# A change to a kernel

A Trainium2 kernel in Tile for eight cores. Each change is traced through the code before it is run; then its result is given, and at the end why.

## The inputs

From the reference program:

~~~python
D_MODEL = 1024
BATCH = 1
SEQ = 256
DEPTH = 2
ATT_HEADS = 8
ATT_HEAD_DIM = 64
ATT_WIDTH = ATT_HEADS * ATT_HEAD_DIM
MOBA_BLOCK = 256
MOBA_TOPK = 3
MOBA_Q_CHUNK = 32
RET_HEADS = 4
RET_HEAD_DIM = 128
RET_WIDTH = RET_HEADS * RET_HEAD_DIM
RET_CHUNK = 128
ROPE_BASE = 10000.0
IN_PROJ_WIDTH = 3 * ATT_WIDTH + 4 * RET_WIDTH
D_FF = 2816
N_EXPERTS = 8
TOP_K = 2
EXPERT_D_FF = 2816
MOE_GROUP = 128
EPS = 1e-6
kernel_name = "hymba_moba_retnet_moe_adaln"
_drawn_inputs = setup_float32
def setup_float32(seed: int = 0) -> dict:
    key = jax.random.key(0)
    ks = jax.random.split(key, 20)
    n_dense = (DEPTH + 1) // 2
    n_moe = DEPTH // 2
    D = D_MODEL
    def nrm(k, shape, scale):
        return jax.random.normal(k, shape, jnp.float32) * scale
    return {
        "x": nrm(ks[0], (BATCH, SEQ, D), 1.0),
        "c": nrm(ks[1], (BATCH, D), 1.0),
        "norm_mix_g": 1.0 + nrm(ks[2], (DEPTH, D), 0.05),
        "norm_ffn_g": 1.0 + nrm(ks[3], (DEPTH, D), 0.05),
        "ada_w": nrm(ks[4], (DEPTH, D, 6 * D), 0.5 * D ** -0.5),
        "ada_b": nrm(ks[5], (DEPTH, 6 * D), 0.02),
        "w_in": nrm(ks[6], (DEPTH, D, IN_PROJ_WIDTH), D ** -0.5),
        "w_out": nrm(ks[7], (DEPTH, ATT_WIDTH + RET_WIDTH, D), (ATT_WIDTH + RET_WIDTH) ** -0.5),
        "att_out_g": 1.0 + nrm(ks[8], (DEPTH, ATT_WIDTH), 0.05),
        "ret_out_g": 1.0 + nrm(ks[9], (DEPTH, RET_WIDTH), 0.05),
        "ffn_w_gate": nrm(ks[10], (n_dense, D, D_FF), D ** -0.5),
        "ffn_w_up": nrm(ks[11], (n_dense, D, D_FF), D ** -0.5),
        "ffn_w_down": nrm(ks[12], (n_dense, D_FF, D), D_FF ** -0.5),
        "router_w": nrm(ks[13], (n_moe, D, N_EXPERTS), D ** -0.5),
        "moe_w_gate": nrm(ks[14], (n_moe, N_EXPERTS, D, EXPERT_D_FF), D ** -0.5),
        "moe_w_up": nrm(ks[15], (n_moe, N_EXPERTS, D, EXPERT_D_FF), D ** -0.5),
        "moe_w_down": nrm(ks[16], (n_moe, N_EXPERTS, EXPERT_D_FF, D), EXPERT_D_FF ** -0.5),
        "final_norm_g": 1.0 + nrm(ks[17], (D,), 0.05),
    }
def setup_float32(seed=0):
    import zlib
    import numpy as np
    out = dict(_drawn_inputs(seed))
    spreads = {}
    factors = {'ret_out_g': 3.415, 'att_out_g': 3.289, 'norm_ffn_g': 3.251}
    for name, (base, spread) in spreads.items():
        noise = np.random.default_rng([zlib.crc32(name.encode()), seed]).standard_normal(out[name].shape)
        drawn = base * np.exp(spread * noise) if base else spread * noise
        out[name] = __import__('jax').numpy.asarray(drawn.astype(out[name].dtype))
    for name, factor in factors.items():
        out[name] = (out[name] * factor).astype(out[name].dtype)
    return out
def setup_inputs():
    return {k: jnp.asarray(v).astype(jnp.bfloat16) for k, v in setup_float32(0).items()}
~~~

## The kernel

This version passes the check below. Parts that the changes do not touch are left out, as marked.

~~~python
import contextlib
import ml_dtypes
import numpy as np
import concourse.bass as bass
import concourse.tile as tile
from concourse import mybir
BF = mybir.dt.bfloat16
F32 = mybir.dt.float32
U32 = mybir.dt.uint32
ALU = mybir.AluOpType
ACT = mybir.ActivationFunctionType
AX = mybir.AxisListType
ALL = ("core_a", "core_b", "hbm")
# ... lines 14 to 20 stand in the diff
        "c": (None, ALL),
        "ada_w": (None, ALL, None),
        "att_out_g": (None, ALL),
        "ret_out_g": (None, ALL),
# ... lines 25 to 31 left out
def _consts():
    bf = ml_dtypes.bfloat16
    p = np.arange(128)
    ident = np.eye(128)
    rot = np.zeros((128, 128))
# ... lines 37 to 41 left out
    ones = np.ones((128, 128))
# ... lines 43 to 45 left out
    blk[64:, 64:] = 1.0 / 128.0
    cmask = np.where(p[None, :] <= p[:, None], 0.0, -1e30)
    freq = 10000.0 ** (-np.arange(64, dtype=np.float64) / 64)
# ... lines 49 to 55 stand in the diff
    lg = np.log(1.0 - 2.0 ** (-5.0 - np.arange(4)))
    dec = np.zeros((8, 128, 256))
    for r in range(8):
        for t in range(2):
# ... lines 60 to 67 stand in the diff
    nc = tc.nc
    out = outs[0]
    first_np, mats_np, dec_np, fcon_np = _consts()
    first_d = nc.inline_tensor(first_np, name="c_first")
    mats_d = nc.inline_tensor(mats_np, name="c_mats")
    dec_d = nc.inline_tensor(dec_np, name="c_dec")
    fcon_d = nc.inline_tensor(fcon_np, name="c_fcon")
    V, S, T, P = nc.vector, nc.scalar, nc.tensor, nc.gpsimd
    ld = nc.sync.dma_start
    ENG = mybir.EngineType
    pid = nc.sync.partition_id()
    half = pid >> 1
    with contextlib.ExitStack() as es:
        cp = es.enter_context(tc.tile_pool(name="cp", bufs=1))
        wp = es.enter_context(tc.tile_pool(name="wp", bufs=1))
        pp = es.enter_context(tc.psum_pool(name="pp", bufs=8))
        es1 = es.enter_context(contextlib.ExitStack())
        tp = es1.enter_context(tc.tile_pool(name="tp", bufs=1))
# ... lines 86 to 89 left out
        def after(b, a):
            dep(b, a, mybir.DependencyClass.NoSync)
        def ps(dt=F32, w=512):
            return pp.tile([128, w if dt == F32 else 1024], dt, tag="ps", name="ps")
        queue = []
        def release(inst, n):
            last = None
            for _ in range(n):
                if not queue:
                    return
                d = queue.pop(0)()
                if inst is not None:
                    dep(d, inst, mybir.DependencyClass.Sync)
                if last is not None:
                    after(d, last)
                last = d
        gu = cp.tile([128, 16, 8, 352], BF, name="gu")
        wd = cp.tile([128, 8, 3, 1024], BF, name="wd")
        guf = gu[:].rearrange("p e k c -> p e (k c)")
        ada = [[guf[:, 15 - 3 * l - j, 0:2048] for j in range(3)] for l in range(2)]
        fg, fu = gu[:, 9], gu[:, 8]
        fd = wd[:, 7]
        rows = cp.tile([128, 128], BF, name="rows")
        rows2 = cp.tile([16, 128], BF, name="rows2")
# ... lines 114 to 120 stand in the diff
                ("ga", 64, 3072, 1), ("va", 64, 1024, 1), ("vr", 64, 2560, 1)]
        def add_w_in(l):
            w = wp.tile([128, 8, 576], BF, tag="w_in", name="w_in")
            wdr = ins["w_in"][l].rearrange("(k p) c -> p k c", p=128)
            o = 0
            for nm, n, base, kind in SEGS:
                off = (half * 128 if kind == 2 else pid * 64) + base
                queue.append(lambda o=o, n=n, off=off: ld(out=w[:, :, o:o + n], in_=wdr[:, :, bass.ds(off, n)]))
                o += n
            return w
        def add_w_out(l):
            w = wp.tile([128, 8, 1024], BF, tag="w_out", name="w_out")
# ... lines 133 to 138 left out
        def add_expert(dst_g, dst_u, dst_d, g, u, d):
            queue.append(lambda: ld(out=dst_g, in_=g.rearrange("(k p) c -> p k c", p=128)))
            queue.append(lambda: ld(out=dst_u, in_=u.rearrange("(k p) c -> p k c", p=128)))
            queue.append(lambda: ld(out=dst_d[:, 0:2, :], in_=d[0:256, :].rearrange("(k p) c -> p k c", p=128)))
            queue.append(lambda: ld(out=dst_d[0:96, 2, :], in_=d[256:352, :]))
        def add_ada(l, j):
# ... lines 145 to 164 stand in the diff
        add_expert(fg, fu, fd, ins["ffn_w_gate"][0], ins["ffn_w_up"][0], ins["ffn_w_down"][0])
        queue.append(lambda: ld(out=fcon[:], in_=fcon_d[:, :]))
        queue.append(lambda: ld(out=wr[:], in_=ins["router_w"][0].rearrange("(k p) e -> p k e", p=128)))
        for j in range(3):
            add_ada(1, j)
        ident = first[:, 0:128]
        mean1024 = first[:, 128:256]
        rot = mats[:, 0:128]
        cos = mats[:, 128:384]
        sin = mats[:, 384:640]
        cmask = mats[:, 640:768]
        blk = mats[:, 768:896]
        ustr = mats[:, 896:1024]
        ones = mats[:, 1024:1152]
        iota64 = mats[:, 1152:1216]
# ... lines 180 to 193 stand in the diff
        V.tensor_scalar(cs[:], cs2[:], 0.5, None, op0=ALU.mult)
        pt = ps(BF)
# ... lines 196 to 209 stand in the diff
                T.matmul(pm[:, j - j0:j - j0 + 1], lhsT=ada[l][j // 16][:, (j % 16) * 128:(j % 16) * 128 + 128],
                         rhs=cs[:], start=True, stop=True)
            return pm
        mod = cp.tile([128, 2, 48], F32, name="mod")
        modf = mod[:].rearrange("p l j -> p (l j)")
        scl = cp.tile([128, 4, 8], F32, name="scl")
        def exchanges(*items):
            with tc.collective(replica_groups=G8, shared_outs=[i[0] for i in items], sems=len(items)) as cc:
                incs = [cc.remote_dma_broadcast_einops(d, s_, remote_sem=r, **kw)
                        for (d, s_, kw), r in zip(items, cc.sems)]
                for (d, s_, kw), r, inc in zip(items, cc.sems, incs):
                    cc.wait_inc(r, inc, acquire=[d])
        def exchange(dst, src, **kw):
            exchanges((dst, src, kw))
        GATHER = dict(repeat="R p f -> S p R f")
        A2A = dict(rearrange="R p S f -> S p R f")
# ... lines 226 to 229 left out
        class Mod:
# ... lines 231 to 236 left out
            def part(self):
                pm = mod_part(self.l, self.j0, self.j1)
                self.inst = V.tensor_copy(self.a[:], pm[:, 0:self.n])
            def item(self):
                return (self.r[:], self.a[:], GATHER)
# ... lines 242 to 245 left out
        m00, m01, m1 = Mod(0, 0, 16), Mod(0, 16, 48), Mod(1, 0, 48)
# ... lines 247 to 252 left out
        pt = ps(BF)
# ... lines 254 to 256 left out
        def bc(ap):
            return ap.unsqueeze(2).to_broadcast([128, 8, 32])
        def bk(ap):
            return ap.unsqueeze(1).to_broadcast([ap.shape[0], 8, 32])
        epst = cp.tile([128, 1], F32, name="epst")
# ... lines 262 to 273 stand in the diff
            pr = ps()
            for k in range(8):
                T.matmul(pr[:, 0:32], lhsT=mean1024, rhs=sq[:, k, :], start=k == 0, stop=k == 7)
            rs = tp.tile([128, 32], F32, tag="rs", name="rs", bufs=2)
            return rs, rsqrt(rs[:], pr[:, 0:32], epst[:])
        def norm_own(l, i, f32=False):
# ... lines 280 to 286 stand in the diff
                V.tensor_tensor(xa[:], xa[:], bc(mod[:, l, 24 * i:24 * i + 8]), op=ALU.add)
                return xa, V.tensor_copy(ho[:], xa[:]), ho
            return xa, V.tensor_tensor(ho[:], xa[:], bc(mod[:, l, 24 * i:24 * i + 8]), op=ALU.add), ho
        def norm_gather(l, i, n):
            _, inst, ho = norm_own(l, i)
            hT = tp.tile([128, 8, 8, 32], BF, tag="hT", name="hT")
            exchanges(*[(hT[:, 4 * h:4 * h + 4], ho[:, 4 * h:4 * h + 4, :], dict(repeat="R p k t -> S p k R t"))
                        for h in range(2)])
            release(inst, n)
# ... lines 296 to 389 stand in the diff
                exchanges(item)
                release(i2, n2)
            sq = tp.tile([128, 8, 32], BF, tag="sq", name="sq")
            V.tensor_tensor(sq[:], ot[:, :, 0, :], ot[:, :, 0, :], op=ALU.mult)
# ... lines 394 to 398 left out
            pr = ps()
# ... lines 400 to 410 left out
            po = ps()
            for m in range(8):
                for r in range(8):
                    T.matmul(po[:, 32 * m:32 * m + 32], lhsT=w_out[:, r, 128 * m:128 * m + 128], rhs=on[:, r, :],
                             start=r == 0, stop=r == 7)
            add_residual(po, mod[:, l, 16:24])
        def add_residual(po, g):
# ... lines 418 to 424 stand in the diff
        act = tp.tile([128, 3, 256], BF, name="fact")
        for f, n in ((0, 128), (1, 128), (2, 96)):
            pgt, put = ps(), ps()
            for pj, w in ((pgt, fg), (put, fu)):
                for k in range(8):
                    T.matmul(pj[0:n, 0:256], lhsT=w[:, k, 128 * f:128 * f + n], rhs=hT[:, k, :, :],
                             start=k == 0, stop=k == 7)
            t1 = tp.tile([128, 256], F32, tag="tg", name="sg")
# ... lines 433 to 439 stand in the diff
            pd = ps()
            for f, n in ((0, 128), (1, 128), (2, 96)):
                T.matmul(pd[:, 0:256], lhsT=fd[0:n, f, 128 * m:128 * m + 128], rhs=act[0:n, f, :],
                         start=f == 0, stop=f == 2)
            cpy = S.copy if m % 2 else V.tensor_copy
            i2 = cpy(pay[:, m // 4, :, m % 4, :], pd[:, 0:256].rearrange("p (s t) -> p s t", t=32))
        m1.part()
        exchanges(*[(rec[:, h], pay[:, h].rearrange("p s m t -> p s (m t)"), A2A) for h in range(2)], m1.item())
        w_out1 = add_w_out(1)
# ... lines 449 to 455 stand in the diff
                T.matmul(po[:, 128 * h:128 * h + 128], lhsT=ident, rhs=rec[:, h, r, :], start=r == 0, stop=r == 7)
        m1.finish()
# ... lines 458 to 464 stand in the diff
        P.tensor_copy(wr32[:], wr[:])
        xa, inst, ho = norm_own(1, 1, True)
        plg = ps()
        for k in range(8):
            T.matmul(plg[0:8, 0:32], lhsT=wr32[:, k, :], rhs=xa[:, k, :], start=k == 0, stop=k == 7)
        lgo = tp.tile([8, 32], F32, name="lgo")
# ... lines 471 to 477 stand in the diff
            T.transpose(pt[:, 128 * j:128 * j + 128], hf[:, 4 * j:4 * j + 4, :], ident)
        htok = tp.tile([128, 2, 128], BF, name="htok")
        S.copy(htok[:].rearrange("p j f -> p (j f)"), pt[:, 0:256])
# ... lines 481 to 485 left out
        mx = tp.tile([128, 2, 8], F32, name="mx")
# ... lines 487 to 492 left out
        def b8(ap):
            return ap.unsqueeze(2).to_broadcast([128, 2, 8])
        i8 = iota8.unsqueeze(1).to_broadcast([128, 2, 8])
# ... lines 496 to 543 stand in the diff
        V.tensor_scalar(nov[:, 0:1], cnt[:], 64.0, None, op0=ALU.is_gt)
        V.scalar_tensor_tensor(nov[:, 1:2], cnt[:], 128.0, nov[:, 0:1], op0=ALU.is_gt, op1=ALU.add)
        V.scalar_tensor_tensor(nov[:, 0:1], cnt[:], 192.0, nov[:, 1:2], op0=ALU.is_gt, op1=ALU.add)
        novr = tp.tile([8, 128], BF, name="novr")
        V.tensor_copy(novr[:], nov[:, 0:1].to_broadcast([8, 128]))
        pcum = ps()
# ... lines 550 to 570 stand in the diff
            V.tensor_reduce(slot[:, :, i], big[:], axis=AX.X, op=ALU.add)
        V.tensor_scalar(slot[:], slot[:], -65.0, None, op0=ALU.add)
        GO = tp.tile([128, 2, OV], BF, name="GO")
        GW = tp.tile([128, 2, OV], BF, name="GW")
        for j in range(2):
            V.tensor_scalar(GO[:, j, :], iotaov, slot[:, j, 0:1], None, op0=ALU.is_equal)
            V.scalar_tensor_tensor(GO[:, j, :], iotaov, slot[:, j, 1:2], GO[:, j, :], op0=ALU.is_equal, op1=ALU.add)
        pgo = ps()
        for j in range(2):
# ... lines 580 to 637 stand in the diff
                T.matmul(py[0:n, 0:128], lhsT=rec[:, r, :], rhs=ident, start=r == 0, stop=r == 7)
            ys = tp.tile([128, 128], BF, tag="ys", name="ys", bufs=2)
# ... lines 640 to 684 stand in the diff
        V.tensor_tensor(tmp[:], fr[:], bc(mod[:, 1, 40:48]), op=ALU.mult)
        V.tensor_tensor(xT[:], xT[:], tmp[:], op=ALU.add)
        xa = tp.tile([128, 8, 32], F32, tag="xa", name="xa")
        P.tensor_tensor(xa[:], xT[:], bc(fing), op=ALU.mult)
        rs, _ = rstd_of_x()
        ho = tp.tile([128, 8, 32], BF, tag="ho", name="ho")
        V.tensor_tensor(ho[:], xa[:], bk(rs[:]), op=ALU.mult)
        pt = ps(BF)
# ... lines 693 to 697 left out
        oa = tp.tile([128, 8, 256], BF, tag="big", name="oa")
# ... lines 699 to 702 left out
~~~

## The check

Each version is built for the chip and then run in the instruction-level simulator with its race detector on. The run must end, and the outputs must be finite and agree with the reference within bounds. A version can fail by a data race, a semaphore race, a deadlock, NaN or inf, wrong values, a read of memory that it has not written, or a refusal by the build. The simulator fills memory that was never written with NaN and refuses most reads of bytes that still belong to an earlier tile. Tile gives a tile its slot at its first write; tiles of one tag take their slots in the order in which the code first writes them, while other ready work may be reordered; a deadlock over slots is found when the kernel is built. The race detector takes semaphore waits and drains, with what follows from them, as order. Queue order serves between TensorE's matmuls and transposes, except in the row-tile case below; on another engine it does not order a compute instruction's write after an earlier compute instruction's read, whatever the distance. It also counts as data races, when nothing orders them, two engines on one PSUM bank and 32-partition quadrant, reads included; two matmuls from different row tiles of one tiling mode into one bank and quadrant; and two Pool instructions in which different Q7 cores both read or both write the same 16 partitions, the cores being counted from each operand's start partition. A wait on an engine's compute instruction covers its earlier compute instructions. Most reads of SBUF or PSUM bytes last written under another tensor's name are refused, padding included.

## Change 1, to the kernel above

~~~diff
--- before.py
+++ after.py
@@ -14,7 +14,7 @@
 G8 = [list(range(8))]
 EPS = 1e-6
 OV = 448
-NF = OV + 8 + 7 + 8
+NF = OV + 8
 def input_shard_spec():
     return {
         "x": (None, ALL, None),
@@ -49,7 +49,7 @@
     ang = np.arange(256)[None, :] * freq[:, None]
     cos = np.concatenate([np.cos(ang)] * 2, 0)
     sin = np.concatenate([np.sin(ang)] * 2, 0)
-    iota64 = np.broadcast_to(np.arange(64.0), (128, 64))
+    iota64 = np.broadcast_to(np.arange(1.0, 65.0), (128, 64))
     first = np.concatenate([ident, mean1024], 1).astype(bf)
     mats = np.concatenate([rot, cos, sin, cmask, blk, ustrict, ones, iota64,
                            ustrict[:, 0:8], uincl[:, 0:8]], 1).astype(bf)
@@ -60,8 +60,8 @@
             diff = (128 * t + p[None, :]) - p[:, None]
             dec[r, :, 128 * t:128 * t + 128] = np.where(
                 diff >= 0, np.exp(np.maximum(diff, 0) * lg[r // 2]), 0.0) * 128 ** -0.5
-    dec = dec.astype(bf)
-    row = np.concatenate([np.arange(OV), np.arange(8), np.arange(7), 64.0 * np.arange(8)]).astype(np.float32)
+    dec = np.concatenate([dec, dec[:, :, 0:128]], 2).astype(bf)
+    row = np.concatenate([np.arange(OV), np.arange(8)]).astype(np.float32)
     fcon = np.concatenate([np.broadcast_to(row, (128, row.size)), np.eye(128)], 1).astype(np.float32)
     return first, mats, dec, np.ascontiguousarray(fcon)
 def kernel(tc, ins, outs):
@@ -114,7 +114,7 @@
         xs = tp.tile([32, 1024], BF, name="xs")
         first = cp.tile([128, 256], BF, name="first")
         mats = cp.tile([128, 1232], BF, name="mats")
-        dec = cp.tile([128, 256], BF, name="dec")
+        dec = cp.tile([128, 384], BF, name="dec")
         fcon = cp.tile([128, NF + 128], F32, name="fcon")
         wr = cp.tile([128, 8, 8], BF, name="wr")
         SEGS = [("qr", 128, 1536, 2), ("kr", 128, 2048, 2), ("qa", 64, 0, 1), ("ka", 64, 512, 1),
@@ -145,20 +145,20 @@
             queue.append(lambda: ld(out=ada[l][j], in_=ins["ada_w"][l, :, 2048 * j:2048 * j + 2048]))
         crow = cp.tile([1, 128], BF, name="crow")
         ld(out=crow[:], in_=ins["c"][0:1, :])
+        add_ada(0, 0)
+        release(None, 1)
         ld(out=first[:], in_=first_d[:, :])
         ld(out=xs[:], in_=ins["x"][0, :, :])
-        add_ada(0, 0)
-        release(None, 1)
         nc.scalar.dma_start(out=rows[0:96, :], in_=ins["ada_b"].rearrange("l (j p) -> (l j) p", p=128))
         nc.scalar.dma_start(out=rows[96:112, :], in_=ins["norm_mix_g"].rearrange("l (j p) -> (l j) p", p=128))
         nc.scalar.dma_start(out=rows[112:128, :], in_=ins["norm_ffn_g"].rearrange("l (j p) -> (l j) p", p=128))
-        nc.scalar.dma_start(out=rows2[0:8, :], in_=ins["final_norm_g"].rearrange("(k p) -> k p", p=128))
+        w_in0 = add_w_in(0)
+        queue.append(lambda: ld(out=mats[:], in_=mats_d[:, :]))
+        queue.append(lambda: ld(out=dec[:], in_=dec_d[bass.ds(pid, 1), :, :].rearrange("a p c -> (a p) c")))
+        queue.append(lambda: ld(out=rows2[0:8, :], in_=ins["final_norm_g"].rearrange("(k p) -> k p", p=128)))
         for l in range(2):
-            nc.scalar.dma_start(out=rows2[8 + l:9 + l, 0:64], in_=ins["att_out_g"][l:l + 1, :])
-            nc.scalar.dma_start(out=rows2[8 + l:9 + l, 64:128], in_=ins["ret_out_g"][l:l + 1, :])
-        w_in0 = add_w_in(0)
-        queue.insert(2, lambda: ld(out=mats[:], in_=mats_d[:, :]))
-        queue.append(lambda: ld(out=dec[:], in_=dec_d[bass.ds(pid, 1), :, :].rearrange("a p c -> (a p) c")))
+            for a, nm in ((0, "att_out_g"), (64, "ret_out_g")):
+                queue.append(lambda l=l, a=a, nm=nm: ld(out=rows2[8 + l:9 + l, a:a + 64], in_=ins[nm][l:l + 1, :]))
         add_ada(0, 1)
         add_ada(0, 2)
         w_out0 = add_w_out(0)
@@ -180,14 +180,13 @@
         cum8 = mats[0:8, 1216:1232]
         iotaov = fcon[:, 0:OV]
         iota8 = fcon[:, OV:OV + 8]
-        iota7 = fcon[:, OV + 8:OV + 15]
         identf = fcon[:, NF:NF + 128]
         pt = ps(BF)
         T.transpose(pt[:, 0:1], crow[:], ident[0:1, 0:1])
         cvec = cp.tile([128, 1], F32, name="cvec")
         V.tensor_copy(cvec[:], pt[:, 0:1])
         th = tp.tile([128, 1], F32, name="th")
-        S.activation(th[:], cvec[:], ACT.Tanh, scale=0.5)
+        thi = S.activation(th[:], cvec[:], ACT.Tanh, scale=0.5)
         cs = cp.tile([128, 1], BF, name="cs")
         cs2 = tp.tile([128, 1], F32, name="cs2")
         V.scalar_tensor_tensor(cs2[:], th[:], 1.0, cvec[:], op0=ALU.add, op1=ALU.mult)
@@ -196,14 +195,15 @@
         T.transpose(pt[:, 0:128], rows[:, :], ident)
         vec = cp.tile([128, 128], F32, name="vec")
         V.tensor_copy(vec[:], pt[:, 0:128])
-        pt = ps(BF)
-        T.transpose(pt[:, 0:10], rows2[0:10, :], ident[0:10, 0:10])
         vec2 = cp.tile([128, 10], F32, name="vec2")
-        V.tensor_copy(vec2[:], pt[:, 0:10])
         fing = vec2[:, 0:8]
         gh = cp.tile([128, 2], F32, name="gh")
-        V.tensor_copy(gh[0:64], vec2[0:64, 8:10])
-        V.tensor_scalar(gh[64:128], vec2[64:128, 8:10], 0.5, None, op0=ALU.mult)
+        def gains_in():
+            pt = ps(BF)
+            T.transpose(pt[:, 0:10], rows2[0:10, :], ident[0:10, 0:10])
+            V.tensor_copy(vec2[:], pt[:, 0:10])
+            V.tensor_copy(gh[0:64], vec2[0:64, 8:10])
+            V.tensor_scalar(gh[64:128], vec2[64:128, 8:10], 0.5, None, op0=ALU.mult)
         def mod_part(l, j0, j1):
             pm = ps()
             for j in range(j0, j1):
@@ -262,12 +262,20 @@
         V.memset(epst[:], EPS)
         one = cp.tile([128, 1], F32, name="one")
         V.memset(one[:], 1.0)
+        table = [None]
+        def ln_table(*prev):
+            i = S.add_instruction(mybir.InstLoadActFuncSet(
+                name=nc.get_next_instruction_name(), engine=ENG.Activation, ins=[], outs=[], act_func_set_id=6))
+            for p_ in prev:
+                after(i, p_)
+            table[0] = i
         def rsqrt(o, i, eps):
-            S.activation(o, i, ACT.Ln, bias=eps)
+            after(S.activation(o, i, ACT.Ln, bias=eps), table[0])
             return S.activation(o, o, ACT.Exp, scale=-0.5)
-        def use_table(func, prev):
-            d = tp.tile([128, 1], F32, tag="dummy", name="dummy", bufs=2)
-            after(S.activation(d[:], one[:], func), prev)
+        def use_tanh(prev):
+            d = tp.tile([128, 1], F32, tag="dummy", name="dummy")
+            after(S.activation(d[:], one[:], ACT.Tanh), prev)
+        ln_table(thi)
         def rstd_of_x():
             sq = tp.tile([128, 8, 32], BF, tag="sq", name="sq")
             V.tensor_tensor(sq[:], xT[:], xT[:], op=ALU.mult)
@@ -280,7 +288,7 @@
             xa = tp.tile([128, 8, 32], F32, tag="xa", name="xa")
             P.tensor_tensor(xa[:], xT[:], bc(scl[:, 2 * l + i, :]), op=ALU.mult)
             rs, e = rstd_of_x()
-            use_table(ACT.Tanh, e)
+            use_tanh(e)
             V.tensor_tensor(xa[:], xa[:], bk(rs[:]), op=ALU.mult)
             ho = tp.tile([128, 8, 32], BF, tag="ho", name="ho")
             if f32:
@@ -296,94 +304,87 @@
             return hT
         def mixer(l, w_in, w_out, n1, n2, extra=None):
             hT = norm_gather(l, 0, n1)
-            gains = gh[:, l:l + 1]
-            proj = [ps() for _ in range(3)]
+            pq, pqk, pgv = ps(), ps(), ps()
             for h in range(2):
-                for t in range(3):
+                for o, n, dst in ((0, 128, pq[:, 0:256]), (128, 128, pq[:, 256:512]), (256, 128, pqk[:, 0:256])):
                     for k in range(4 * h, 4 * h + 4):
-                        T.matmul(proj[t][:, 0:256], lhsT=w_in[:, k, 128 * t:128 * t + 128], rhs=hT[:, k, :, :],
-                                 start=k == 0, stop=k == 7)
-            pg = ps()
+                        T.matmul(dst, lhsT=w_in[:, k, o:o + n], rhs=hT[:, k, :, :], start=k == 0, stop=k == 7)
+            qs = tp.tile([128, 2, 256], BF, tag="qs", name="qs")
+            for t in range(2):
+                S.copy(qs[:, t, :], pq[:, 256 * t:256 * t + 256])
+            prot = ps()
+            for t in range(2):
+                T.matmul(prot[:, 256 * t:256 * t + 256], lhsT=rot, rhs=qs[:, t, :], start=True, stop=True)
+            qa = tp.tile([64, 256], BF, tag="qa", name="qa")
+            ka = tp.tile([64, 256], BF, tag="ka", name="ka")
+            S.activation(qa[:], pqk[0:64, 0:256], ACT.Copy, scale=0.125)
+            V.tensor_copy(ka[:], pqk[64:128, 0:256])
+            pss = ps()
+            T.matmul(pss[:, 0:128], lhsT=ident, rhs=cmask, start=True, stop=False)
+            T.matmul(pss[:, 0:128], lhsT=qa[:, 0:128], rhs=ka[:, 0:128], start=False, stop=True)
+            T.matmul(pss[:, 128:256], lhsT=qa[:, 128:256], rhs=ka[:, 0:128], start=True, stop=True)
+            T.matmul(pss[:, 256:384], lhsT=ident, rhs=cmask, start=True, stop=False)
+            T.matmul(pss[:, 256:384], lhsT=qa[:, 128:256], rhs=ka[:, 128:256], start=False, stop=True)
             for k in range(8):
-                T.matmul(pg[64:128, 0:256], lhsT=w_in[:, k, 384:448], rhs=hT[:, k, :, :],
+                T.matmul(pgv[64:128, 0:256], lhsT=w_in[:, k, 384:448], rhs=hT[:, k, :, :],
                          start=k == 0, stop=k == 7)
-            pv = ps()
             for j in range(2):
                 for k in range(8):
-                    T.matmul(pv[:, 128 * j:128 * j + 128], lhsT=hT[:, k, 4 * j:4 * j + 4, :], rhs=w_in[:, k, 448:576],
-                             start=k == 0, stop=k == 7)
-            qa = tp.tile([64, 256], BF, tag="qa", name="qa")
-            ka = tp.tile([64, 256], BF, tag="ka", name="ka")
-            qss = []
-            for t in range(2):
-                qs = tp.tile([128, 256], BF, tag="qs", name="qs", bufs=2)
-                S.activation(qs[:], proj[t][:, 0:256], ACT.Copy)
-                qss.append(qs)
-            S.activation(qa[:], proj[2][0:64, 0:256], ACT.Copy, scale=0.125)
-            S.copy(ka[:], proj[2][64:128, 0:256])
+                    T.matmul(pgv[:, 256 + 128 * j:384 + 128 * j], lhsT=hT[:, k, 4 * j:4 * j + 4, :],
+                             rhs=w_in[:, k, 448:576], start=k == 0, stop=k == 7)
+            if extra:
+                gains_in()
+            gains = gh[:, l:l + 1]
+            t1 = tp.tile([128, 2, 256], BF, tag="t1", name="t1")
+            V.tensor_tensor(t1[:], qs[:], cos.unsqueeze(1).to_broadcast([128, 2, 256]), op=ALU.mult)
+            t2 = tp.tile([128, 2, 256], BF, tag="t2", name="t2")
+            V.tensor_tensor(t2[:], prot[:].rearrange("p (a t) -> p a t", a=2),
+                            sin.unsqueeze(1).to_broadcast([128, 2, 256]), op=ALU.mult)
+            qr = tp.tile([128, 2, 256], BF, tag="qr", name="qr")
+            V.tensor_tensor(qr[:], t1[:], t2[:], op=ALU.add)
+            pe = tp.tile([128, 384], BF, tag="pe", name="pe")
+            nm = tp.tile([128, 2], F32, tag="nm", name="nm")
+            sm = tp.tile([128, 2], F32, tag="sm", name="sm")
+            ri = tp.tile([128, 2], F32, tag="ri", name="ri")
+            for qt, (a, b) in enumerate(((0, 128), (128, 384))):
+                V.tensor_reduce(nm[:, qt:qt + 1], pss[:, a:b], axis=AX.X, op=ALU.max, negate=True)
+                ei = S.activation(pe[:, a:b], pss[:, a:b], ACT.Exp, bias=nm[:, qt:qt + 1], accum_out=sm[:, qt:qt + 1])
+            ptp = ps(BF)
+            for qt, (a, b) in enumerate(((0, 128), (128, 384))):
+                V.reciprocal(ri[:, qt:qt + 1], sm[:, qt:qt + 1])
+                V.tensor_scalar(pe[:, a:b], pe[:, a:b], ri[:, qt:qt + 1], None, op0=ALU.mult)
+                for c in range(a, b, 128):
+                    T.transpose(ptp[:, c:c + 128], pe[:, c:c + 128], ident)
+            prs = ps()
+            T.matmul(prs[:, 0:256], lhsT=qr[:, 1, 0:128], rhs=qr[:, 0, :], start=True, stop=True)
+            T.matmul(prs[:, 256:384], lhsT=qr[:, 1, 128:256], rhs=qr[:, 0, 128:256], start=True, stop=True)
+            sT = tp.tile([128, 384], BF, tag="sT", name="sT")
+            V.tensor_tensor(sT[:], prs[:, 0:384], dec[:], op=ALU.mult)
             va = tp.tile([128, 256], BF, tag="va", name="va")
+            S.copy(va[:], pgv[:, 256:512])
             pay = tp.tile([128, 8, 2, 32], BF, tag="pay", name="pay")
             tg = tp.tile([128, 256], F32, tag="tg", name="tg")
-            S.activation(tg[64:128, :], pg[64:128, 0:256], ACT.Tanh, scale=0.5)
-            S.copy(va[:], pv[:, 0:256])
-            tgg = tp.tile([128, 256], F32, tag="tgg", name="tgg")
-            V.scalar_tensor_tensor(tgg[64:128, :], tg[64:128, :], 1.0, pg[64:128, 0:256], op0=ALU.add, op1=ALU.mult)
-            P.tensor_scalar(pay[64:128, :, 1, :], tgg[64:128, :].rearrange("p (s t) -> p s t", t=32),
+            ti = S.activation(tg[64:128, :], pgv[64:128, 0:256], ACT.Tanh, scale=0.5)
+            V.scalar_tensor_tensor(tg[64:128, :], tg[64:128, :], 1.0, pgv[64:128, 0:256], op0=ALU.add, op1=ALU.mult)
+            P.tensor_scalar(pay[64:128, :, 1, :], tg[64:128, :].rearrange("p (s t) -> p s t", t=32),
                             gains[64:128, :], None, op0=ALU.mult)
             P.tensor_copy(pay[0:64, :, 1, :], gains[0:64, :].unsqueeze(2).to_broadcast([64, 8, 32]))
-            rots = []
-            for t in range(2):
-                qs = qss[t]
-                pr = ps()
-                T.matmul(pr[:, 0:256], lhsT=rot, rhs=qs[:], start=True, stop=True)
-                t1 = tp.tile([128, 256], BF, tag="t1", name="t1", bufs=2)
-                V.tensor_tensor(t1[:], qs[:], cos, op=ALU.mult)
-                t2 = tp.tile([128, 256], BF, tag="t2", name="t2", bufs=2)
-                V.tensor_tensor(t2[:], pr[:, 0:256], sin, op=ALU.mult)
-                qr = tp.tile([128, 256], BF, tag="qr", name="qr", bufs=2)
-                V.tensor_tensor(qr[:], t1[:], t2[:], op=ALU.add)
-                rots.append(qr)
-            pT = tp.tile([128, 2, 256], BF, tag="pT", name="pT")
-            for qt in range(2):
-                pss = ps()
-                if qt == 1:
-                    T.matmul(pss[:, 0:128], lhsT=qa[:, 128:256], rhs=ka[:, 0:128], start=True, stop=True)
-                o = 128 * qt
-                T.matmul(pss[:, o:o + 128], lhsT=ident, rhs=cmask, start=True, stop=False)
-                T.matmul(pss[:, o:o + 128], lhsT=qa[:, o:o + 128], rhs=ka[:, o:o + 128], start=False, stop=True)
-                n = o + 128
-                nm = tp.tile([128, 1], F32, tag="nm", name="nm", bufs=2)
-                V.tensor_reduce(nm[:], pss[:, 0:n], axis=AX.X, op=ALU.max, negate=True)
-                pe = tp.tile([128, 256], BF, tag="pe", name="pe", bufs=2)
-                sm = tp.tile([128, 1], F32, tag="sm", name="sm", bufs=2)
-                S.activation(pe[:, 0:n], pss[:, 0:n], ACT.Exp, bias=nm[:], accum_out=sm[:])
-                ri = tp.tile([128, 1], F32, tag="ri", name="ri", bufs=2)
-                V.reciprocal(ri[:], sm[:])
-                V.tensor_scalar(pe[:, 0:n], pe[:, 0:n], ri[:], None, op0=ALU.mult)
-                ptp = ps(BF)
-                for kt in range(qt + 1):
-                    T.transpose(ptp[:, 128 * kt:128 * kt + 128], pe[:, 128 * kt:128 * kt + 128], ident)
-                S.copy(pT[:, 0:qt + 1, o:o + 128], ptp[:, 0:n].rearrange("p (k t) -> p k t", t=128))
-            sT = tp.tile([128, 2, 256], BF, tag="sT", name="sT")
-            for kt in range(2):
-                pss = ps()
-                o = 128 * kt
-                T.matmul(pss[:, 0:256 - o], lhsT=rots[1][:, o:o + 128], rhs=rots[0][:, o:256], start=True, stop=True)
-                V.tensor_tensor(sT[:, kt, o:256], pss[:, 0:256 - o], dec[:, 0:256 - o], op=ALU.mult)
-            poa = ps()
-            por = ps()
-            for po, src, c0, p0 in ((por, sT, 64, 64), (poa, pT, 0, 0)):
-                T.matmul(po[p0:p0 + 64, 0:128], lhsT=va[:, c0:c0 + 64], rhs=src[:, 0, 0:128], start=True, stop=True)
-                T.matmul(po[p0:p0 + 64, 128:256], lhsT=va[:, c0:c0 + 64], rhs=src[:, 0, 128:256], start=True, stop=False)
-                T.matmul(po[p0:p0 + 64, 128:256], lhsT=va[:, 128 + c0:128 + c0 + 64], rhs=src[:, 1, 128:256], start=False, stop=True)
-            i1 = S.copy(pay[64:128, :, 0, :], por[64:128, 0:256].rearrange("p (s t) -> p s t", t=32))
-            use_table(ACT.Ln, i1)
-            i2 = V.tensor_copy(pay[0:64, :, 0, :], poa[0:64, 0:256].rearrange("p (s t) -> p s t", t=32))
+            pT = tp.tile([128, 384], BF, tag="pT", name="pT")
+            S.copy(pT[:], ptp[:, 0:384])
+            ln_table(ei, ti)
+            po = ps()
+            for src, c0, p0 in ((sT, 64, 64), (pT, 0, 0)):
+                T.matmul(po[p0:p0 + 64, 0:256], lhsT=va[:, c0:c0 + 64], rhs=src[:, 0:256], start=True, stop=False)
+                T.matmul(po[p0:p0 + 64, 128:256], lhsT=va[:, 128 + c0:128 + c0 + 64], rhs=src[:, 256:384],
+                         start=False, stop=True)
+            if extra:
+                extra.part()
+            S.copy(pay[64:128, :, 0, :], po[64:128, 0:256].rearrange("p (s t) -> p s t", t=32))
+            i2 = V.tensor_copy(pay[0:64, :, 0, :], po[0:64, 0:256].rearrange("p (s t) -> p s t", t=32))
             ot = tp.tile([128, 8, 2, 32], BF, tag="ot", name="ot")
             item = (ot[:].rearrange("p r a t -> p r (a t)"), pay[:].rearrange("p s a t -> p s (a t)"), A2A)
             if extra:
-                extra.part()
-                exchanges(item, extra.item())
+                exchanges(extra.item(), item)
                 release(i2, n2)
                 extra.finish()
             else:
@@ -418,7 +419,7 @@
             tmp = tp.tile([128, 8, 32], F32, tag="res", name="res")
             V.tensor_tensor(tmp[:], po[:, 0:256].rearrange("p (k t) -> p k t", t=32), bc(g), op=ALU.mult)
             V.tensor_tensor(xT[:], xT[:], tmp[:], op=ALU.add)
-        mixer(0, w_in0, w_out0, 13, 6, m01)
+        mixer(0, w_in0, w_out0, 18, 6, m01)
         make_scale(0, 1)
         w_in1 = add_w_in(1)
         hT = norm_gather(0, 1, 9)
@@ -433,7 +434,7 @@
             i1 = S.activation(t1[0:n], pgt[0:n, 0:256], ACT.Tanh, scale=0.5)
             V.scalar_tensor_tensor(t1[0:n], t1[0:n], 1.0, pgt[0:n, 0:256], op0=ALU.add, op1=ALU.mult)
             V.scalar_tensor_tensor(act[0:n, f, :], t1[0:n], 0.5, put[0:n, 0:256], op0=ALU.mult, op1=ALU.mult)
-        use_table(ACT.Ln, i1)
+        ln_table(i1)
         pay = tp.tile([128, 2, 8, 4, 32], BF, name="rpay")
         rec = tp.tile([128, 2, 8, 128], BF, tag="hT", name="rrec")
         for m in range(8):
@@ -449,7 +450,7 @@
         for e in range(8):
             add_expert(gu[:, 2 * e], gu[:, 2 * e + 1], wd[:, e],
                        ins["moe_w_gate"][0, e], ins["moe_w_up"][0, e], ins["moe_w_down"][0, e])
-        release(i2, 4)
+        release(i2, 3)
         po = ps()
         for h in range(2):
             for r in range(8):
@@ -458,7 +459,7 @@
         make_scale(1, 0)
         make_scale(1, 1)
         add_residual(po, mod[:, 0, 40:48])
-        mixer(1, w_in1, w_out1, 7, 5)
+        mixer(1, w_in1, w_out1, 7, 4)
         es1.close()
         tp = es.enter_context(tc.tile_pool(name="tm", bufs=1))
         wr32 = tp.tile([128, 8, 8], F32, name="wr32")
@@ -471,7 +472,7 @@
         V.tensor_copy(lgo[:], plg[0:8, 0:32])
         lga = tp.tile([8, 8, 32], F32, name="lga")
         hf = tp.tile([128, 8, 32], BF, name="hf")
-        exchanges((hf[:], ho[:], A2A), (lga[:], lgo[:], GATHER))
+        exchanges((lga[:], lgo[:], GATHER), (hf[:], ho[:], A2A))
         release(inst, 3)
         pt = ps(BF)
         for j in range(2):
@@ -496,48 +497,31 @@
         sel = [tp.tile([128, 2, 8], F32, name=f"sel{i}") for i in range(2)]
         for i in range(2):
             V.tensor_tensor(sel[i][:], i8, b8(mif[:, :, i]), op=ALU.is_equal)
-        msk = tp.tile([128, 2, 8], F32, name="msk")
-        V.tensor_tensor(msk[:], sel[0][:], sel[1][:], op=ALU.add)
         mskb = tp.tile([128, 2, 8], BF, name="mskb")
-        V.tensor_copy(mskb[:], msk[:])
+        V.tensor_tensor(mskb[:], sel[0][:], sel[1][:], op=ALU.add)
         ppos = ps()
         T.matmul(ppos[:, 0:8], lhsT=ustr, rhs=mskb[:, 0, :], start=True, stop=True)
         T.matmul(ppos[:, 8:16], lhsT=ustr, rhs=mskb[:, 1, :], start=True, stop=False)
         T.matmul(ppos[:, 8:16], lhsT=ones, rhs=mskb[:, 0, :], start=False, stop=True)
         for j in range(2):
             T.matmul(ppos[0:8, 16:17], lhsT=mskb[:, j, :], rhs=ones[:, 0:1], start=j == 0, stop=j == 1)
-        posm = tp.tile([128, 2, 8], F32, name="posm")
+        posm = tp.tile([128, 2, 8], BF, name="posm")
         V.scalar_tensor_tensor(posm[:].rearrange("p j e -> p (j e)"), ppos[:, 0:16], 1.0,
-                               msk[:].rearrange("p j e -> p (j e)"), op0=ALU.add, op1=ALU.mult)
-        posb = tp.tile([128, 2, 8], BF, name="posb")
-        V.tensor_scalar(posb[:], posm[:], -1.0, None, op0=ALU.add)
+                               mskb[:].rearrange("p j e -> p (j e)"), op0=ALU.add, op1=ALU.mult)
         G = tp.tile([128, 2, 8, 64], BF, name="G")
-        for j in range(2):
-            V.tensor_tensor(G[:, j], iota64.unsqueeze(1).to_broadcast([128, 8, 64]),
-                            posb[:, j, :].unsqueeze(2).to_broadcast([128, 8, 64]), op=ALU.is_equal)
+        hso = tp.tile([128, 512], BF, name="hso")
         pgat = ps()
-        for j in range(2):
-            T.matmul(pgat[:], lhsT=htok[:, j, :], rhs=G[:, j], start=j == 0, stop=j == 1)
-        hso = tp.tile([128, 512], BF, name="hso")
-        V.tensor_copy(hso[:, 0:256], pgat[:, 0:256])
-        i1 = S.copy(hso[:, 256:512], pgat[:, 256:512])
+        for a, b in ((0, 2), (2, 4), (4, 8)):
+            n = b - a
+            for j in range(2):
+                V.tensor_tensor(G[:, j, a:b], iota64.unsqueeze(1).to_broadcast([128, n, 64]),
+                                posm[:, j, a:b].unsqueeze(2).to_broadcast([128, n, 64]), op=ALU.is_equal)
+            for j in range(2):
+                T.matmul(pgat[:, 64 * a:64 * b], lhsT=htok[:, j, :], rhs=G[:, j, a:b], start=j == 0, stop=j == 1)
+            i1 = S.copy(hso[:, 64 * a:64 * b], pgat[:, 64 * a:64 * b])
         hs = wp.tile([128, 8, 1024], BF, tag="w_out", name="hs")
-        exchanges(*[(hs[:, :, a:b], hso[:, a:b], GATHER) for a, b in ((0, 128), (128, 256), (256, 512))])
+        exchanges(*[(hs[:, :, OV + a:OV + b], hso[:, a:b], GATHER) for a, b in ((0, 128), (128, 256), (256, 512))])
         release(i1, 4)
-        wts = tp.tile([128, 2, 2], F32, name="wts")
-        dd = tp.tile([128, 2], F32, name="dd")
-        V.tensor_tensor(dd[:], mx[:, :, 1], mx[:, :, 0], op=ALU.subtract)
-        ee = tp.tile([128, 2], F32, name="ee")
-        S.activation(ee[:], dd[:], ACT.Exp)
-        V.tensor_scalar(dd[:], ee[:], 1.0, None, op0=ALU.add)
-        V.reciprocal(wts[:, :, 0], dd[:])
-        V.tensor_tensor(wts[:, :, 1], ee[:], wts[:, :, 0], op=ALU.mult)
-        wsel = tp.tile([128, 2, 8], F32, name="wsel")
-        wse2 = tp.tile([128, 2, 8], F32, name="wse2")
-        V.tensor_tensor(wsel[:], sel[0][:], b8(wts[:, :, 0]), op=ALU.mult)
-        V.tensor_tensor(wse2[:], sel[1][:], b8(wts[:, :, 1]), op=ALU.mult)
-        wselb = tp.tile([128, 2, 8], BF, name="wselb")
-        V.tensor_tensor(wselb[:], wsel[:], wse2[:], op=ALU.add)
         cnt = tp.tile([8, 1], F32, name="cnt")
         V.tensor_copy(cnt[:], ppos[0:8, 16:17])
         nov = tp.tile([8, 2], F32, name="nov")
@@ -550,21 +534,14 @@
         T.matmul(pcum[:, 0:16], lhsT=novr[:], rhs=cum8, start=True, stop=True)
         ovb = tp.tile([128, 16], F32, name="ovb")
         V.tensor_copy(ovb[:], pcum[:, 0:16])
-        tbl = tp.tile([1, 8], mybir.dt.int32, name="tbl")
-        le = tp.tile([1, 7, 8], F32, name="le")
-        V.tensor_tensor(le[:], iota7[0:1].unsqueeze(2).to_broadcast([1, 7, 8]),
-                        ovb[0:1, 8:16].unsqueeze(1).to_broadcast([1, 7, 8]), op=ALU.is_ge)
-        tf = tp.tile([1, 8], F32, name="tf")
-        V.tensor_reduce(tf[:, 0:7], le[:], axis=AX.X, op=ALU.add)
-        V.tensor_scalar(tf[:, 0:7], tf[:, 0:7], 7.0, None, op0=ALU.min)
-        V.tensor_copy(tf[:, 7:8], ovb[0:1, 15:16])
-        V.tensor_copy(tbl[:], tf[:])
+        tbl = tp.tile([1, 16], mybir.dt.int32, name="tbl")
+        V.tensor_tensor(tbl[:, 0:8], ovb[0:1, 8:16], ovb[0:1, 0:8], op=ALU.subtract)
+        V.tensor_scalar(tbl[:, 8:16], ovb[0:1, 0:8], 64.0, None, op0=ALU.mult)
         ovs = tp.tile([128, 2, 8], F32, name="ovs")
         V.scalar_tensor_tensor(ovs[:], ovb[:, 0:8].unsqueeze(1).to_broadcast([128, 2, 8]), 64.0, posm[:],
                                op0=ALU.mult, op1=ALU.add)
         big = tp.tile([128, 2, 8], F32, name="big")
-        V.tensor_scalar(big[:], posm[:], 64.5, None, op0=ALU.is_gt)
-        V.tensor_tensor(ovs[:], ovs[:], big[:], op=ALU.mult)
+        V.scalar_tensor_tensor(ovs[:], posm[:], 64.5, ovs[:], op0=ALU.is_gt, op1=ALU.mult)
         slot = tp.tile([128, 2, 2], F32, name="slot")
         for i in range(2):
             V.tensor_tensor(big[:], ovs[:], sel[i][:], op=ALU.mult)
@@ -580,58 +557,31 @@
             T.matmul(pgo[:, 0:OV], lhsT=htok[:, j, :], rhs=GO[:, j, :], start=j == 0, stop=j == 1)
         hoo = tp.tile([128, OV], BF, name="hoo")
         S.copy(hoo[:], pgo[:, 0:OV])
-        gw = tp.tile([128, 2, 8, 64], BF, name="gw")
-        for j in range(2):
-            V.tensor_tensor(gw[:, j], G[:, j], wselb[:, j, :].unsqueeze(2).to_broadcast([128, 8, 64]), op=ALU.mult)
-        for j in range(2):
-            V.tensor_scalar(GW[:, j, :], iotaov, slot[:, j, 1:2], wts[:, j, 1:2], op0=ALU.is_equal, op1=ALU.mult)
-            V.tensor_scalar(GO[:, j, :], iotaov, slot[:, j, 0:1], wts[:, j, 0:1], op0=ALU.is_equal, op1=ALU.mult)
-            V.tensor_tensor(GW[:, j, :], GW[:, j, :], GO[:, j, :], op=ALU.add)
-        gwT = tp.tile([128, 8, 256], BF, tag="big", name="gwT")
-        def make_gwT(src, n, first_tile):
-            pt = ps(BF)
-            for st in range((n + 127) // 128):
-                w = min(128, n - 128 * st)
-                for j in range(2):
-                    T.transpose(pt[0:w, 256 * st + 128 * j:256 * st + 128 * j + 128],
-                                src[:, j, 128 * st:128 * st + w], ident)
-            full = n // 128
-            S.copy(gwT[:, first_tile:first_tile + full, :].rearrange("p s t -> p (s t)"), pt[:, 0:256 * full])
-            if n % 128:
-                S.copy(gwT[0:n % 128, first_tile + full, :], pt[0:n % 128, 256 * full:256 * full + 256])
-        make_gwT(gw[:].rearrange("p j e c -> p j (e c)"), 512, 0)
-        make_gwT(GW[:], OV, 4)
+        exchanges((hs[:, :, 0:OV], hoo[:], GATHER))
         acc = ps()
         started = [False]
-        def expert_block(e, cols, dst, engines_dyn=None):
+        def expert_block(e, rhs, dst):
             pgu = ps()
-            for w in range(2):
-                for f, n in ((0, 128), (1, 128), (2, 96)):
-                    for k in range(8):
-                        if engines_dyn is None:
-                            lw = gu[:, 2 * e + w, k, 128 * f:128 * f + n]
-                        else:
-                            lw = gu[:, bass.ds(e * 2 + w, 1), k, 128 * f:128 * f + n].rearrange("p a c -> p (a c)")
-                        T.matmul(pgu[0:n, 192 * w + 64 * f:192 * w + 64 * f + 64], lhsT=lw, rhs=hs[:, k, cols:cols + 64],
-                                 start=k == 0, stop=k == 7)
             t1 = tp.tile([128, 192], F32, tag="et", name="et", bufs=2)
             ac = tp.tile([128, 3, 64], BF, tag="ea", name="ea", bufs=2)
-            for n, a, b in ((128, 0, 128), (96, 128, 192)):
+            for f, n in ((0, 128), (1, 128), (2, 96)):
+                a, b = 64 * f, 64 * f + 64
+                for w in range(2):
+                    for k in range(8):
+                        T.matmul(pgu[0:n, 192 * w + a:192 * w + b], lhsT=gu[:, 2 * e + w, k, 128 * f:128 * f + n],
+                                 rhs=rhs(k), start=k == 0, stop=k == 7)
                 S.activation(t1[0:n, a:b], pgu[0:n, a:b], ACT.Tanh, scale=0.5)
                 V.scalar_tensor_tensor(t1[0:n, a:b], t1[0:n, a:b], 1.0, pgu[0:n, a:b], op0=ALU.add, op1=ALU.mult)
-                V.scalar_tensor_tensor(ac[0:n].rearrange("p f c -> p (f c)")[:, a:b], t1[0:n, a:b], 0.5,
-                                       pgu[0:n, 192 + a:192 + b], op0=ALU.mult, op1=ALU.mult)
+                V.scalar_tensor_tensor(ac[0:n, f, :], t1[0:n, a:b], 0.5, pgu[0:n, 192 + a:192 + b],
+                                       op0=ALU.mult, op1=ALU.mult)
             pd = ps()
-            for m in range(8):
-                for f, n in ((0, 128), (1, 128), (2, 96)):
-                    if engines_dyn is None:
-                        lw = wd[0:n, e, f, 128 * m:128 * m + 128]
-                    else:
-                        lw = wd[0:n, bass.ds(e, 1), f, 128 * m:128 * m + 128].rearrange("p a c -> p (a c)")
-                    T.matmul(pd[:, 64 * m:64 * m + 64], lhsT=lw, rhs=ac[0:n, f, :], start=f == 0, stop=f == 2)
+            for f, n in ((0, 128), (1, 128), (2, 96)):
+                for m in range(8):
+                    T.matmul(pd[:, 64 * m:64 * m + 64], lhsT=wd[0:n, e, f, 128 * m:128 * m + 128], rhs=ac[0:n, f, :],
+                             start=f == 0, stop=f == 2)
             pv3 = pd[:].rearrange("p (m c) -> p m c", c=64)
-            S.copy(dst[:, 0:4], pv3[:, 0:4])
-            return V.tensor_copy(dst[:, 4:8], pv3[:, 4:8])
+            S.copy(dst(0, 4), pv3[:, 0:4])
+            return V.tensor_copy(dst(4, 8), pv3[:, 4:8])
         def combine(rec, n, st, last):
             py = ps()
             for r in range(8):
@@ -640,45 +590,83 @@
             V.tensor_copy(ys[0:n], py[0:n, 0:128])
             T.matmul(acc[:, 0:256], lhsT=ys[0:n], rhs=gwT[0:n, st, :], start=not started[0], stop=last)
             started[0] = True
-        NOV = (128, 128, 192)
+        gwT = tp.tile([128, 8, 256], BF, tag="big", name="gwT")
+        def scatter_matrices():
+            wts = tp.tile([128, 2, 2], F32, name="wts")
+            dd = tp.tile([128, 2], F32, name="dd")
+            V.tensor_tensor(dd[:], mx[:, :, 1], mx[:, :, 0], op=ALU.subtract)
+            ee = tp.tile([128, 2], F32, name="ee")
+            S.activation(ee[:], dd[:], ACT.Exp)
+            V.tensor_scalar(dd[:], ee[:], 1.0, None, op0=ALU.add)
+            V.reciprocal(wts[:, :, 0], dd[:])
+            V.tensor_tensor(wts[:, :, 1], ee[:], wts[:, :, 0], op=ALU.mult)
+            wsel = tp.tile([128, 2, 8], F32, name="wsel")
+            wse2 = tp.tile([128, 2, 8], F32, name="wse2")
+            V.tensor_tensor(wsel[:], sel[0][:], b8(wts[:, :, 0]), op=ALU.mult)
+            V.tensor_tensor(wse2[:], sel[1][:], b8(wts[:, :, 1]), op=ALU.mult)
+            wselb = tp.tile([128, 2, 8], BF, name="wselb")
+            V.tensor_tensor(wselb[:], wsel[:], wse2[:], op=ALU.add)
+            gw = tp.tile([128, 2, 8, 64], BF, name="gw")
+            for j in range(2):
+                V.tensor_tensor(gw[:, j], G[:, j], wselb[:, j, :].unsqueeze(2).to_broadcast([128, 8, 64]), op=ALU.mult)
+            for j in range(2):
+                V.tensor_scalar(GW[:, j, :], iotaov, slot[:, j, 1:2], wts[:, j, 1:2], op0=ALU.is_equal, op1=ALU.mult)
+                V.tensor_scalar(GO[:, j, :], iotaov, slot[:, j, 0:1], wts[:, j, 0:1], op0=ALU.is_equal, op1=ALU.mult)
+                V.tensor_tensor(GW[:, j, :], GW[:, j, :], GO[:, j, :], op=ALU.add)
+            def make_gwT(src, n, first_tile):
+                pt = ps(BF)
+                for st in range((n + 127) // 128):
+                    w = min(128, n - 128 * st)
+                    for j in range(2):
+                        T.transpose(pt[0:w, 256 * st + 128 * j:256 * st + 128 * j + 128],
+                                    src[:, j, 128 * st:128 * st + w], ident)
+                full = n // 128
+                S.copy(gwT[:, first_tile:first_tile + full, :].rearrange("p s t -> p (s t)"), pt[:, 0:256 * full])
+                if n % 128:
+                    S.copy(gwT[0:n % 128, first_tile + full, :], pt[0:n % 128, 256 * full:256 * full + 256])
+            make_gwT(gw[:].rearrange("p j e c -> p j (e c)"), 512, 0)
+            make_gwT(GW[:], OV, 4)
         opt = wp.tile([128, 8, 576], BF, tag="w_in", name="opt")
         P.memset(opt[:, :, 0:OV], 0.0)
-        opay = [opt[:, :, 0:128], opt[:, :, 128:256], opt[:, :, 256:448]]
+        engs = [ENG.PE, ENG.Activation, ENG.DVE]
         recs = []
         for q in range(4):
             pay = tp.tile([128, 8, 128], BF, tag="mpay", name="mpay", bufs=2)
             for h in range(2):
-                i1 = expert_block(2 * q + h, 64 * (2 * q + h), pay[:, :, 64 * h:64 * h + 64])
-            rec = tp.tile([128, 8, 192], BF, tag="mrec", name="mrec", bufs=3)[:, :, 0:128]
-            exchanges((rec, pay[:], A2A))
-            release(i1, (6, 99, 0, 0)[q])
-            if q == 0:
-                exchanges((hs[:, :, 512:512 + OV], hoo[:], GATHER))
+                e = 2 * q + h
+                i1 = expert_block(e, lambda k: hs[:, k, OV + 64 * e:OV + 64 * e + 64],
+                                  lambda a, b: pay[:, a:b, 64 * h:64 * h + 64])
+                if e == 0:
+                    release(i1, 99)
+                    scatter_matrices()
+                    _, nv = nc.values_load_multi_w_load_instructions(tbl[0:1, 0:8], engines=engs, min_val=0, max_val=3)
+                    _, off = nc.values_load_multi_w_load_instructions(
+                        tbl[0:1, 8:16], engines=engs[1:], min_val=0, max_val=OV - 64,
+                        skip_runtime_bounds_check_because="512 routed slots leave at most seven blocks; unused ones are not read")
+                def more(lvl):
+                    with tc.If(nv[e] > lvl):
+                        hx = tp.tile([128, 8, 64], BF, tag="hx", name="hx", bufs=2)
+                        o = off[e] + 64 * lvl
+                        V.tensor_copy(hx[:, 0:4], hs[:, 0:4, bass.ds(o, 64)])
+                        S.copy(hx[:, 4:8], hs[:, 4:8, bass.ds(o, 64)])
+                        expert_block(e, lambda k: hx[:, k, :], lambda a, b: opt[:, a:b, bass.ds(o, 64)])
+                        if lvl < 2:
+                            more(lvl + 1)
+                more(0)
+            rec = tp.tile([128, 8, 128], BF, tag="mrec", name="mrec", bufs=2)
+            exchanges((rec[:], pay[:], A2A))
             recs.append(rec)
             if q:
                 combine(recs[q - 1], 128, q - 1, False)
-        engs = [ENG.PE, ENG.Activation, ENG.DVE]
-        nb = nc.values_load(tbl[0:1, 7:8], engines=engs, min_val=0, max_val=7)
-        eb = [nc.values_load(tbl[0:1, b:b + 1], engines=[ENG.PE], min_val=0, max_val=7) for b in range(7)]
+        orec = tp.tile([128, 8, OV], BF, name="orec")
+        exchanges((orec[:], opt[:, :, 0:OV], A2A))
         combine(recs[3], 128, 3, False)
-        def overflow(b, stop, piece, o):
-            with tc.If(nb > b):
-                expert_block(eb[b], 512 + 64 * b, opay[piece][:, :, 64 * (b - o):64 * (b - o) + 64], True)
-                if b + 1 < stop:
-                    overflow(b + 1, stop, piece, o)
-        orecs = []
-        for i, (b0, b1) in enumerate(((0, 2), (2, 4), (4, 7))):
-            overflow(b0, b1, i, b0)
-            rec = tp.tile([128, 8, 192], BF, tag="mrec", name="orec", bufs=3)[:, :, 0:NOV[i]]
-            exchanges((rec, opay[i], A2A))
-            orecs.append(rec)
-        combine(orecs[0], 128, 4, False)
-        combine(orecs[1], 128, 5, False)
-        combine(orecs[2][:, :, 0:128], 128, 6, False)
-        combine(orecs[2][:, :, 128:192], 64, 7, True)
+        for i in range(4):
+            n = min(128, OV - 128 * i)
+            combine(orec[:, :, 128 * i:128 * i + n], n, 4 + i, i == 3)
         fo = tp.tile([128, 256], BF, name="fo")
         i1 = S.copy(fo[:], acc[:, 0:256])
-        use_table(ACT.Ln, i1)
+        ln_table(i1)
         fr = tp.tile([128, 8, 32], BF, name="fr")
         exchanges((fr[:], fo[:].rearrange("p (s t) -> p s t", t=32), A2A))
         tmp = tp.tile([128, 8, 32], F32, tag="res", name="res")
~~~

### Trace

1. Hunks in order.
- Constants: `NF` shrinks to 456, `iota64` becomes 1..64, `dec` gains 128 columns, `row` loses two pieces.
- Loads: `mats`, `dec`, `rows2` and the gains go through `queue`; `add_ada(0, 0)` moves up.
- `gains_in()` now holds the `rows2` transpose and the writes of `vec2` and `gh`.
- `ln_table` replaces most `use_table` calls with an explicit table load.
- Mixer: `proj[0..2]` become `pq` (two projections) and `pqk`; `pg` and `pv` become `pgv`; scores share `pss`, retention scores `prs`, outputs `po`.
- Release counts: 13 to 18, 4 to 3, 5 to 4.
- Router: `lga` goes before `hf`; `posm` becomes bf16; gathers run in three pieces; `hs` places overflow at 0:448 and main blocks at 448:960.
- Experts: the block is reordered by `f`; overflow is per expert under nested `tc.If`, with `hx`, dynamic columns in `hs` and `opt`; one `orec` exchange.

2. Queue counts. Is everything loaded before it is read? `add_w_in(0)` gives 7, then `mats`, `dec`, `final_norm_g` make 10, four gain rows make 14, two `ada` pieces make 16. The old count of 13 was 7 + 2 + 2 + w_out less the 2 that `release(m00.inst, 2)` issues, so w_out gives 4, the new total is 20 and 18 remain. `mixer(0, w_in0, w_out0, 18, 6, m01)` releases these 18 inside `norm_gather`, before the projections are traced. Next: 4 expert + `fcon` + `wr` = 6. Then 3 `ada` and 7 `w_in` make 10, of which 9 go; 1 + 2 of w_out's 4 = 3, matching `release(i2, 3)`. The other 2 of w_out and the experts then get 7 + 4 + 3 + 4 = 18, which is 16 of the experts' 32, and `release(i1, 99)` after expert 0 issues the other 16. Expert 0 needs the first four, and expert 1 is traced after the release. The counts close.

3. `gains_in`. It reads `rows2[0:10, :]`. Rows 0:8 come from `final_norm_g`; rows 8 and 9 from columns 0:64 and 64:128 of two gain loads each. Every byte has a writer under that name in the 18. `gains = gh[:, l:l + 1]` follows the call, and layer 1 reuses `gh`.

4. The projections. Do `pq`'s two halves keep their sums?
`ps()` gives `[128, 512]` fp32, 2048 bytes per partition, exactly one bank. The lines are
`for h in range(2):`
`for o, n, dst in ((0, 128, pq[:, 0:256]), (128, 128, pq[:, 256:512]), ...)`
`T.matmul(dst, ..., start=k == 0, stop=k == 7)` with `k` from 4h to 4h+3.
By hand:
- h=0, first dst: k=0 has start; bits of columns 0:256 become set; k=1..3 add. Columns 0:256 hold the sum over k=0..3, and the group is open.
- h=0, second dst: k=0 has start on columns 256:512. The Trainium skill's PSUM page says that such a matmul clears the bits of the whole 2 KiB bank over the quadrants written. M is 128, so all four quadrants are cleared. The bits of 0:256 are now clear, their data intact. k=1..3 add into 256:512.
- h=0, third dst: `pqk`, another bank, no effect here.
- h=1, first dst: k=4 has no start and finds clear bits, so it overwrites columns 0:256 and sets them; k=5..7 add. The final value is the sum over k=4..7 only.
- h=1, second dst: its bits are still set, so k=4..7 add and the key projection is complete.
Thus `pq[:, 0:256]`, the retention query, loses contraction blocks 0 to 3, half of D_MODEL. The passing code used one bank per `t`, so its interleave was harmless. For these matmuls into one bank, queue order on TensorE is the written order and needs no wait, so there is no race to report.

5. Does the loss reach the output? `qs[:, 0, :]` copies it, `qr[:, 0, :]` rotates it, `prs` multiplies it by the keys, `sT` and `po[64:128]` carry it to `pay[64:128, :, 0, :]`. Half of the random projection is gone, so score directions change per key, which a later normalisation cannot undo. `ret_out_g` is scaled by 3.415, so this path weighs heavily in both layers.

6. Other shared banks. `pss`: each group is closed before the next start, and 0:128 is finished when 128:256 starts; clearing bits leaves data. `pgv`: the same, three groups in sequence. `po`: start on `[64:128, 0:256]`, then an add on 128:256 with bits set; the other pass starts on partitions 0:64, other quadrants. `acc` and `prs` also hold. In `expert_block` every region finishes its k loop before the next start; in the reordered `pd`, however, must a second look be taken: `for f` is outer and `for m` inner, with `start=f == 0`.

7. `pd` by hand. f=0, m=0: start on columns 0:64. f=0, m=1: start on 64:128 clears the whole bank's bits, including 0:64. This goes on to m=7, after which only 448:512 has set bits. f=1, m=0: no start, clear bits, so it overwrites 0:64 and loses f=0. Likewise m=1..6; m=7 adds. f=2 adds everywhere. So output blocks 0..6 lack hidden rows 0:128 for every expert. This is a second fault of the same kind, certain on every schedule.

8. Attention layout. `pe` 0:128 is q1·k1, 128:256 q2·k1, 256:384 q2·k2; transposed, `pT[:, 0:256]` is k1 against all queries and 256:384 k2 against q2, as `po` reads it. `dec` columns 256:384 repeat 0:128, which the k2/q2 block needs. Sound.

9. Routing. `posm` holds rank plus one, at most 256, exact in bf16; zero matches nothing in 1..64. Overflow column is 64·ovb + posm − 65, at least 0. `nv` is at most 3, matching levels 0..2. Worst `o + 64` is 448 + 128 + 64 = 640 by unrelated maxima, but real offsets plus levels stay under seven blocks, 448. The `opt` memset precedes the dynamic writes, and `opt[:, :, 0:OV]` is wholly written.

10. Space. `mrec` falls from 9216 to 4096 bytes; `orec` adds 7168 and `hx` 2048; `dec` adds 256. Printed tiles come to roughly 174112 for `cp` and `wp` plus 42048 for `tm`, about 216160, against about 212992 (the skill's ≈208 KiB). This total assumes unseen lines, such as the home of `xT`, and that every tag is reserved at once. It is a real risk of a refusal, but not settled by printed lines.

11. Weighing. Steps 4 and 7 are certain on every schedule: by the PSUM page, on a chip, finite, wrong sums without an error. The space question would come earlier if the estimate holds, yet rests on guessed parts. The forecast is wrong values, met first through `pq` and again in `pd`.

Verdict before the run: it gives wrong values (chance of passing: 3 in 100).

### Result

The version was refused by the build.

~~~text
ValueError: Not enough space for pool "tm" with 41.46875 kb per partition, max_allocated=0 in MemoryType.SB. There was 37.8125 kb per partition left
Pool allocated at kernel.py:534
~~~

## Trying a fix

Step 10 found it: "tm" wants 41.46875 kb, 37.8125 kb is left, so 3744 bytes are missing. `orec` adds 7168; the `w_out` slot can hold it once `hs` is dead. Steps 4 and 7 name open groups sharing a bank in `pq` and `pd`; both are mended too.

~~~diff
--- before.py
+++ after.py
@@ -305,12 +305,12 @@
         def mixer(l, w_in, w_out, n1, n2, extra=None):
             hT = norm_gather(l, 0, n1)
-            pq, pqk, pgv = ps(), ps(), ps()
+            pq, pk, pqk, pgv = ps(), ps(), ps(), ps()
             for h in range(2):
-                for o, n, dst in ((0, 128, pq[:, 0:256]), (128, 128, pq[:, 256:512]), (256, 128, pqk[:, 0:256])):
+                for o, n, dst in ((0, 128, pq[:, 0:256]), (128, 128, pk[:, 0:256]), (256, 128, pqk[:, 0:256])):
                     for k in range(4 * h, 4 * h + 4):
                         T.matmul(dst, lhsT=w_in[:, k, o:o + n], rhs=hT[:, k, :, :], start=k == 0, stop=k == 7)
             qs = tp.tile([128, 2, 256], BF, tag="qs", name="qs")
-            for t in range(2):
-                S.copy(qs[:, t, :], pq[:, 256 * t:256 * t + 256])
+            for t, pj in enumerate((pq, pk)):
+                S.copy(qs[:, t, :], pj[:, 0:256])
             prot = ps()
             for t in range(2):
@@ -576,6 +576,6 @@
                                        op0=ALU.mult, op1=ALU.mult)
             pd = ps()
-            for f, n in ((0, 128), (1, 128), (2, 96)):
-                for m in range(8):
+            for m in range(8):
+                for f, n in ((0, 128), (1, 128), (2, 96)):
                     T.matmul(pd[:, 64 * m:64 * m + 64], lhsT=wd[0:n, e, f, 128 * m:128 * m + 128], rhs=ac[0:n, f, :],
                              start=f == 0, stop=f == 2)
@@ -659,5 +659,5 @@
             if q:
                 combine(recs[q - 1], 128, q - 1, False)
-        orec = tp.tile([128, 8, OV], BF, name="orec")
+        orec = wp.tile([128, 8, OV], BF, tag="w_out", name="orec")
         exchanges((orec[:], opt[:, :, 0:OV], A2A))
         combine(recs[3], 128, 3, False)
~~~

Without `orec`, "tm" needs 34.46875 kb of the 37.8125 kb left. Its exchange comes after the last reader of `hs`, so the shared slot closes no cycle. `pq` and `pk` have a bank each, and every `pd` group ends before the next starts. One more PSUM tile is live for a short time. The dynamic columns, nested `tc.If` and register loads could hide another fault. Chance of passing: 66 in 100.

The patched version passed the check.

The build accepts the layout and the check passes, so the patch cures the refusal for the check; it was not run on a chip. It gives up the packed `pq` bank and the `f`-outer order in `pd`, and the `orec` exchange now waits for `hs` to be dead. The separate banks and the `pd` order were tested only together with the move, so the run does not prove either necessary. The dynamic columns and nested `tc.If` passed as written.

## Why change 1 failed

Without `offset=`, a pool's request adds up its tags, each at its largest tile times `bufs`; tiles of different tags share nothing. Before the change the overflow receives carried `tag="mrec"` and took turns in three slots with the main ones. `orec` under its own default tag lost that sharing, and the smaller `mrec` did not pay for it together with `hx`.

On a chip. The build refuses this version, so no program exists and nothing reaches a chip.

The trace in hindsight. Step 10 found the overrun: 216,160 bytes against about 212,800, about 3,300 too many. The run's shortfall was 3,744; the trace's "tm" figure, 42,048, was 416 too low. Step 11 then set this aside as resting "on guessed parts" and ranked steps 4 and 7 first. A build refusal comes before any matmul runs, and the one guessed tile that step 10 names, `xT`, is 8 × 32 × 4 = 1,024 bytes if fp32, less than the overrun.

Steps 4 and 7 follow the skill's rule that a start clears written-bits over the whole bank. Those two faults were never run: nothing was built before the try, and the patched version removes both. The kernel before the change, which passed, has neither. Their wrong sums on a chip therefore rest on the rule and the code, not on a message.

Step 9's 640 takes 448 as the largest offset, but the code declares `max_val=OV - 64`, which is 384. With unrelated maxima the worst `o + 64` is then 384 + 128 + 64 = 576, exactly the width of `opt`. An offset of 448 can be loaded, but only where all seven blocks lie before that expert; its own `nv` is then 0 and the offset is never used. Step 9's conclusion is unaffected.

To carry over. When a change adds a tag, enlarges a tile or raises `bufs` while memory is nearly full, add up in bytes every tag's largest tile times its `bufs`, and compare the sum with what the other open pools leave. If the printed tiles alone exceed the limit, rank that refusal above any numerical fault.
